# A change to a kernel

A Trainium2 kernel in raw Bass. Each change is traced through the code before it is run; then its result is given, and at the end why.

## The inputs

From the reference program:

~~~python
D_MODEL = 1024
BATCH = 1
SEQ = 512
DEPTH = 1
GRID_W = 64
CTX_LEN = 256
NA_HEADS = 8
NA_HEAD_DIM = 64
NA_WIDTH = NA_HEADS * NA_HEAD_DIM
NA_KH = 8
NA_KW = 16
NA_QB_W = 16
NA_KB_W = NA_QB_W + NA_KW
NA_NCB = GRID_W // NA_QB_W
HG_HEADS = 4
HG_DK = 128
HG_WIDTH = HG_HEADS * HG_DK
HG_CHUNK = 64
MIX_WIDTH = NA_WIDTH + HG_WIDTH
IN_COLS = 3 * NA_WIDTH + 5 * HG_WIDTH
PEER_HEADS = 8
PEER_NKEYS = 128
PEER_EXPERTS = PEER_NKEYS * PEER_NKEYS
PEER_TOPK = 16
PEER_DQ = 256
PEER_BLOCK = 128
N_MOD = 6
EPS = 1e-6
DEPTH_2 = 2
N_MEM = 256
HEAD_DIM = 64
N_MEM_HEADS = 4
MEM_WIDTH = N_MEM_HEADS * HEAD_DIM
CONV_WIDTH = D_MODEL - MEM_WIDTH
CONV_K = 3
N_Q_HEADS = CONV_WIDTH // HEAD_DIM
N_KV_HEADS = 4
GROUP = N_Q_HEADS // N_KV_HEADS
Q_WIDTH = N_Q_HEADS * HEAD_DIM
KV_WIDTH = N_KV_HEADS * HEAD_DIM
A_PROJ = 3 * CONV_WIDTH + MEM_WIDTH
B_PROJ = Q_WIDTH + MEM_WIDTH
WINDOW = 128
BLOCK = 128
REL_BUCKETS = 32
REL_MAX_DIST = 128
N_A = DEPTH_2 // 2
N_B = DEPTH_2 - N_A
def setup_inputs(seed=0):
    out = dict(first_inputs(seed))
    for name, value in second_inputs(seed + 1).items():
        if name != "x":
            out[name + "_2"] = value
    return out
def setup_inputs(seed=0):
    import zlib
    import numpy as np
    out = dict(_drawn_inputs(seed))
    spreads = {}
    factors = {'b_mod': 3.397,
     'norm1': 3.205,
     'na_rpb': 8.0,
     'hg_lb': 3.259,
     'hg_norm': 4.134,
     'kv_norm_2': 6.553,
     'b_sinks_2': 8.0,
     'mem_norm_2': 8.0}
    for name, (base, spread) in spreads.items():
        noise = np.random.default_rng([zlib.crc32(name.encode()), seed]).standard_normal(out[name].shape)
        drawn = base * np.exp(spread * noise) if base else spread * noise
        out[name] = jnp.asarray(drawn.astype(out[name].dtype))
    for name, factor in factors.items():
        out[name] = (out[name] * factor).astype(out[name].dtype)
    return out
~~~

## The kernel

This version passes the check below. Parts that the changes do not touch are left out, as marked.

~~~python
from contextlib import ExitStack
import numpy as np
import concourse.bass as bass
from concourse import mybir
from concourse.alu_op_type import AluOpType as ALU
ACT = mybir.ActivationFunctionType
AX = mybir.AxisListType
F32 = mybir.dt.float32
F32R = mybir.dt.float32r
U32 = mybir.dt.uint32
ds = bass.ds
P = 128
D, T, L, MEM = 1024, 512, 256, 256
KC = D // P
TT, LT = T // P, L // P
# ... lines 16 to 19 left out
HG_H, DK = 4, 128
CH = 128
NCH = T // CH
LEVELS = 7
# ... lines 24 to 42 left out
class Chain:
    def __init__(self, engine, sem):
        self.engine, self.sem, self.done, self.turn = engine, sem, 0, 0
# ... lines 46 to 49 left out
    def loop(self, i, per):
        self.before, self.per, self.turn, self.done = self.done, per, i * per + self.done, 0
    def end(self, turns):
        assert self.done == self.per, (self.done, self.per)
        self.done, self.turn = self.before + turns * self.per, 0
def program(nc, io, out):
    whole = ExitStack()
    def sb(name, shape, dt=F32, on=whole):
        return on.enter_context(nc.sbuf_tensor(name, shape, dt))
    def sem(name):
        return whole.enter_context(nc.semaphore(name))
    ps = whole.enter_context(nc.psum_tensor("ps", [P, 8, 512], F32))
# ... lines 62 to 64 left out
    hT = sb("hT", [P, KC, T])
# ... lines 66 to 74 left out
    wslot = wring[:, :].rearrange("p (s k n) -> p s k n", s=6, k=KC)
    SLOTS = 6
    w_landed = [sem(f"w_landed{u}") for u in range(SLOTS)]
    mm_done = [sem(f"mm_done{u}") for u in range(SLOTS)]
    evacuated = [sem(f"evacuated{u}") for u in range(SLOTS)]
    landed, turns, left = [0] * SLOTS, [1] * SLOTS, [1] * SLOTS
# ... lines 81 to 83 left out
        for dst, src in pieces:
            sp.dma_start(dst, src).then_inc(w_landed[u], 16)
    def weights_in(pe, u, it, pieces=1):
        pe.wait_ge(w_landed[u], 16 * (landed[u] + pieces * (it + 1)))
    def project(pe, u, it, bank, rhs, pieces=1):
# ... lines 89 to 101 left out
    hi_ready = [sem(f"hi_ready{u}") for u in range(SPLIT)]
    split_done = [sem(f"split_done{u}") for u in range(SPLIT)]
    rhs_hi_ready, rhs_ready = sem("rhs_hi_ready"), sem("rhs_ready")
# ... lines 105 to 109 left out
    def load_split(sp, u, t, *pieces):
        sp.wait_ge(split_done[u], splits[u] + t)
        sp.nop(nofuse=True)
        for dst, src in pieces:
            sp.dma_start(dst, src).then_inc(w_landed[u], 16)
    def split_hi(act, parts, u, t, pieces=1):
        weights_in(act, u, t, pieces)
        act.wait_ge(mm_done[u], turns[u] + t)
        act.activation(parts[0][:, u, :, :], wslot[:, u, :, :], ACT.Copy).then_inc(hi_ready[u], 1)
    def split_lo(dve, parts, u, t):
        dve.wait_ge(hi_ready[u], his[u] + t + 1)
        dve.tensor_tensor(parts[1][:, u, :, :], wslot[:, u, :, :], parts[0][:, u, :, :].bitcast(F32), ALU.subtract).then_inc(split_done[u], 1)
    def rhs_hi(act, parts, src):
        for k in range(KC):
            act.activation(parts[2][:, k, :], src[:, k, :], ACT.Copy).then_inc(rhs_hi_ready, 1)
    def rhs_lo(dve, parts, src):
        for k in range(KC):
            dve.wait_ge(rhs_hi_ready, rhs_chunks[0] + k + 1)
            dve.tensor_tensor(parts[3][:, k, :], src[:, k, :], parts[2][:, k, :].bitcast(F32), ALU.subtract).then_inc(rhs_ready, 1)
    def product(pe, parts, u, t, bank, hi, lo, n=KC, chunk_in=None):
# ... lines 130 to 137 left out
        mm.then_inc(mm_done[u], 1)
# ... lines 139 to 146 left out
    norm_squared, norm_summed, norm_meaned, norm_rooted, norm_scaled, norm_chain = [sem(f"norm_{s}") for s in ("squared", "summed", "meaned", "rooted", "scaled", "chain")]
    norms = dict(parts=0, scaled=0)
    def rms_block(name, parts, eps):
        base, scaled_before = norms["parts"], norms["scaled"]
        with ExitStack() as local:
            sq = sb(f"{name}_sq", [P, KC, T], on=local)
            with nc.Block() as block:
                @block.scalar
                def _(act):
                    done = scaled_before
                    for n, (src, N, outs) in enumerate(parts, base):
                        if n > base:
                            act.wait_ge(norm_summed, n)
                        for h in range(2):
                            act.activation(sq[:, 4 * h:4 * h + 4, 0:N], src[:, 4 * h:4 * h + 4, :], ACT.Square).then_inc(norm_squared, 1)
# ... lines 162 to 180 left out
                def _(dve):
                    link = Chain(dve, norm_chain)
                    link.done = base
                    for n, (src, N, outs) in enumerate(parts, base):
# ... lines 185 to 188 left out
                        for dst, gain, shift in outs:
                            for k in range(KC):
                                dve.scalar_tensor_tensor(dst[:, k, :], src[:, k, :], gain(k), rstd[:, 0:N], ALU.mult, ALU.mult).then_inc(norm_scaled, 1)
        norms["parts"] += len(parts)
        norms["scaled"] += KC * sum(len(outs) for _, _, outs in parts)
    att_scored, att_logit_ready, att_exp_ready, att_prob_ready, att_turned, att_pT_ready, att_weighted = [
        sem(f"att_{x}") for x in ("scored", "logit_ready", "exp_ready", "prob_ready", "turned", "pT_ready", "weighted")]
    att_units = [1]
    class Attention:
# ... lines 198 to 206 left out
        def end(self, turns):
            att_units[0] += self.n * turns
# ... lines 209 to 274 left out
    def att_act(act, a, i, after=lambda v: None):
        for u in range(a.n + a.lag):
# ... lines 277 to 283 left out
            if u >= a.lag:
# ... lines 285 to 288 left out
                act.activation(a.pT[:, v % 2, 0:n], turn_bank(a, v)[:, 0:n],
                               ACT.Copy).then_inc(att_pT_ready, 1)
# ... lines 291 to 301 left out
    lb = sb("lb", [P, 2, 2, HG_H])
    ctx_mem = ExitStack()
    with ctx_mem:
        ctxT = sb("ctxT", [P, KC, L], on=ctx_mem)
        na_stack = ctx_mem.enter_context(ExitStack())
        na_bias = sb("na_bias", [P, NA_H, 16, GRID_W], on=na_stack)
        with ExitStack() as local:
# ... lines 309 to 320 left out
            consts_in, rows_in, rpb_in = sem("consts_in"), sem("rows_in"), sem("rpb_in")
            tok_in = [sem(f"tok_in{n}") for n in range(TT + 2 * LT)]
            rows_turned, silu_ready = sem("rows_turned"), sem("silu_ready")
            x_turned, x_ready = sem("x_turned"), sem("x_ready")
            rpb_turned, rpb_ready, rpb_spread, bias_ready = sem("rpb_turned"), sem("rpb_ready"), sem("rpb_spread"), sem("bias_ready")
            scr_written, bias_in = sem("scr_written"), sem("bias_in")
            na_zero, setup_v, cT_ready = sem("na_zero"), sem("setup_v"), sem("cT_ready")
# ... lines 328 to 330 left out
            with nc.Block() as block:
                @block.sync
                def _(sp):
                    for dst, name in ((ident, "ident"), (spread, "spread"), (inbucket, "inbucket"), (farmask, "farmask"), (ones, "ones")):
                        sp.dma_start(dst[:, :], io["const_" + name]).then_inc(consts_in, 16)
# ... lines 336 to 340 left out
                    for n in range(TT + 2 * LT):
                        src, r = ((io["x"], n) if n < TT else (io["ctx"], n - TT) if n < TT + LT else (io["mem"], n - TT - LT))
                        sp.dma_start(tok[:, n, :], src[r * P:(r + 1) * P, :]).then_inc(tok_in[n], 16)
# ... lines 344 to 364 left out
                def _(pe):
                    for u in range(SLOTS):
                        pe.sem_inc(mm_done[u], 1)
                        pe.sem_inc(evacuated[u], 1)
                    for u in range(SPLIT):
                        pe.sem_inc(split_done[u], 1)
                    for credit in (att_scored, att_logit_ready, att_exp_ready, att_prob_ready, att_turned, att_pT_ready, att_weighted):
                        pe.sem_inc(credit, 1)
# ... lines 373 to 392 left out
                    with pe.Fori(0, 6 * KC // 2 // MS) as i:
                        for u in range(MS):
# ... lines 395 to 399 left out
                            mm.then_inc(mm_done[u], 1)
                @block.scalar
                def _(act):
                    act.wait_ge(cT_ready, 1)
                    act.activation(cT[:, :, :], cT[:, :, :], ACT.Silu).then_inc(silu_ready, 1)
                @block.vector
                def _(dve):
# ... lines 407 to 417 left out
                    for g, (t0, k) in enumerate(groups):
                        dve.wait_ge(x_turned, g + 1)
                        dst = (xT[:, k, :] if t0 == 0 else (ctxT if t0 == TT else memT)[:, k:k + 2, :].rearrange("p k n -> p (k n)"))
                        dve.tensor_copy(dst, ps[:, g % 4, :]).then_inc(x_ready, 1)
                    for u in range(MS):
                        dve.wait_ge(mm_done[u], turns[u] + 6 * KC // 2 // MS)
# ... lines 424 to 439 left out
        with ExitStack() as local:
# ... lines 441 to 446 left out
            evac_qkv, pair_out, mask_in, na_v = sem("na_evac"), sem("na_pair_out"), sem("na_mask_in"), sem("na_chain")
# ... lines 448 to 457 left out
            with nc.Block() as block:
                @block.sync
                def _(sp):
                    sp.dma_start(colmask[:, :], io["const_colmask"]).then_inc(mask_in, 16)
                    with sp.Fori(0, PAIRS) as i:
                        for u in range(3):
                            load_weights(sp, u, i, (wslot[:, u, :, :], weights(io["w_in"], i * P + u * NA_H * DH)))
                @block.tensor
                def _(pe):
                    pe.sem_inc(evac_qkv, 5)
                    pe.sem_inc(pair_out, 1)
                    with pe.Fori(0, PAIRS) as i:
                        pe.wait_ge(att_logit_ready, a.at(i))
                        pe.wait_ge(evac_qkv, 5 * i + 5)
                        for u, (bank, rhs) in enumerate([(ps[:, 0, :], hT), (ps[:, 1, :], hT)]):
                            weights_in(pe, u, i)
                            for k in range(KC):
                                mm = pe.matmul(bank, wslot[:, u, k, :], rhs[:, k, :], start=k == 0, stop=k == KC - 1)
                            if u == 0:
                                mm.then_inc(mm_done[0], 1)
                        for k in range(KC):
                            mm = pe.matmul(ps[:, 2, 0:L], wslot[:, 1, k, :], ctxT[:, k, :], start=k == 0, stop=k == KC - 1)
                        mm.then_inc(mm_done[1], 1)
                        weights_in(pe, 2, i)
                        for t in range(TT + LT):
                            src, c = (hT, t) if t < TT else (ctxT, t - TT)
                            bank = ps[:, 3, t * P:(t + 1) * P] if t < TT else ps[:, 2, L + c * P:L + (c + 1) * P]
                            for k in range(KC):
                                mm = pe.matmul(bank, src[:, k, c * P:(c + 1) * P], wslot[:, 2, k, :], start=k == 0, stop=k == KC - 1)
                        mm.then_inc(mm_done[2], 1)
# ... lines 488 to 490 left out
                def _(act):
                    with act.Fori(0, PAIRS) as i:
                        act.wait_ge(att_weighted, a.at(i))
                        act.wait_ge(mm_done[0], turns[0] + i + 1)
                        act.activation(qT[:, :], ps[:, 0, :], ACT.Copy, scale=DH ** -0.5).then_inc(evac_qkv, 1)
                        act.wait_ge(mm_done[2], turns[2] + i + 1)
                        act.activation(kT[:, T:T + L], ps[:, 2, 0:L], ACT.Copy).then_inc(evac_qkv, 1)
                        act.activation(v[:, TT:TT + LT, :].rearrange("p t n -> p (t n)"), ps[:, 2, L:2 * L], ACT.Copy).then_inc(evac_qkv, 1)
                        att_act(act, a, i)
                        act.wait_ge(att_weighted, a.at(i) + a.n)
                        act.activation(yT[:, i, :], ps[:, 6, :], ACT.Copy).then_inc(pair_out, 1)
                @block.vector
                def _(dve):
# ... lines 504 to 506 left out
                    with dve.Fori(0, PAIRS) as i:
                        link.loop(i, att_links(a) + 1)
# ... lines 509 to 512 left out
                        dve.wait_ge(mm_done[1], turns[1] + i + 1)
                        dve.tensor_copy(kT[:, 0:T], ps[:, 1, :]).then_inc(evac_qkv, 1)
                        dve.wait_ge(mm_done[2], turns[2] + i + 1)
                        dve.tensor_copy(v[:, 0:TT, :].rearrange("p t n -> p (t n)"), ps[:, 3, :]).then_inc(evac_qkv, 1)
                        att_dve(dve, a, i, link, zeros)
                    link.end(PAIRS)
            end_ring(3, PAIRS)
            a.end(PAIRS)
        na_stack.close()
        with ExitStack() as local:
# ... lines 523 to 525 left out
            gate = sb("hg_gate", [P, T], on=local)
            v = sb("hg_v", [P, TT + LT, P], on=local)
            f = sb("hg_f", [P, 2, T + L], on=local)
            key = sb("hg_key", [P, 2, T + L], on=local)
            b = sb("hg_b", [P, 2, T + L], on=local)
            cut = sb("hg_cut", [P, LEVELS, T], on=local)
            kd = sb("hg_kd", [P, T + L], on=local)
            eb = sb("hg_eb", [P, 2, T], on=local)
            qe = sb("hg_qe", [P, 2, T], on=local)
            kdT = sb("hg_kdT", [P, TT + LT, P], on=local)
            masked = sb("hg_masked", [P, 2, LEVELS + 1, CH], on=local)
            at_ = sb("hg_at", [P, 2, NCH, CH], on=local)
# ... lines 538 to 546 stand in the diff
                                                                       sem("hg_meaned"), sem("hg_rooted"), sem("hg_head_done"))
            COL0 = 3 * NA_H * DH
            HW = HG_H * DK
            order = [list(range(NCH)), list(range(NCH))[::-1]]
            last_of = [lambda c: c * CH + CH - 1, lambda c: c * CH]
            def halves(x, n, d):
                half = CH >> (n + 1)
                y = x.rearrange("p (b e j) -> p b e j", e=2, j=half)
                lo, hi = y[:, :, 0, :], y[:, :, 1, :]
                return (hi, lo, lo[:, :, half - 1:half]) if d == 0 else (lo, hi, hi[:, :, 0:1])
            with nc.Block() as block:
                @block.sync
                def _(sp):
# ... lines 560 to 593 stand in the diff
                                pe.wait_ge(kdT_ready, 4 * i + 2)
                            for t in range(TT + LT):
                                mm = pe.transpose(ps[:, 4 + t // 4, t % 4 * P:(t % 4 + 1) * P], kd[:, t * P:(t + 1) * P], ident[:, :])
                            mm.then_inc(turned, 1)
                            pe.wait_ge(kdT_ready, 4 * i + 2 * d + 2)
                            if d:
                                pe.wait_ge(states_ready, 2 * i + 1)
                            for c in order[d][:-1]:
                                pe.matmul(ps[:, 6, c * P:(c + 1) * P], kdT[:, c, :], v[:, c, :], start=True, stop=True)
                            c = order[d][-1]
# ... lines 604 to 610 stand in the diff
                                pe.wait_ge(masked_ready, 8 * i + max(n - 1, 0) + 1)
                                for l in range(LEVELS + 1):
# ... lines 613 to 620 stand in the diff
                                mm = pe.matmul(ps[:, 7, c * CH:(c + 1) * CH], state[:, d, c, :], qe[:, d, c * CH:(c + 1) * CH], start=False, stop=d == 1)
# ... lines 622 to 656 stand in the diff
                    dve.wait_ge(lb_ready, 1)
# ... lines 658 to 670 stand in the diff
                        link(last)
                        dve.tensor_scalar(key[:, :, :], f[:, :, :], -1.0, 1.0, ALU.mult, ALU.add).then_inc(gates, 1)
                        dve.wait_ge(logs, i + 1)
                        for d in range(2):
                            go_ctx = go[:, 1, 0:1].broadcast_to([P, L])
                            flip = (lambda x: x) if d == 0 else (lambda x: x[:, ::-1])
                            dve.tensor_tensor_scan(flip(b[:, d, 0:T]), flip(go[:, d, :]), flip(f[:, d, 0:T]), 0.0, ALU.mult, ALU.add)
                            last = dve.tensor_tensor_scan(flip(b[:, d, T:T + L]), go_ctx, flip(f[:, d, T:T + L]), 0.0, ALU.mult, ALU.add)
                        link(last)
                        for d in range(2):
                            b4 = b[:, d, 0:T].rearrange("p (c j) -> p c j", j=CH)
                            end = b4[:, :, CH - 1:CH] if d == 0 else b4[:, :, 0:1]
                            ctx_end = b[:, d, T + L - 1:T + L] if d == 0 else b[:, d, T:T + 1]
                            if d:
                                dve.wait_ge(turned, 2 * i + 1)
                            dve.tensor_tensor(kd[:, 0:T].rearrange("p (c j) -> p c j", j=CH), end.broadcast_to([P, NCH, CH]), b4, ALU.subtract)
                            dve.tensor_tensor(kd[:, T:T + L], ctx_end.broadcast_to([P, L]), b[:, d, T:T + L], ALU.subtract).then_inc(args, 1)
                            if d:
                                dve.wait_ge(multiplied, 8 * i + 4)
                            for l in range(LEVELS):
                                bq, bk, mid = halves(b[:, d, 0:T], l, d)
                                oq, ok, _ = halves(cut[:, l, :], l, d)
# ... lines 693 to 695 left out
                            last.then_inc(args, 1)
                            dve.wait_ge(exps, 6 * i + 3 * d + 1)
                            dve.tensor_tensor(kd[:, :], kd[:, :], key[:, d, :], ALU.mult).then_inc(kd_ready, 1)
                            dve.wait_ge(exps, 6 * i + 3 * d + 2)
                            dve.tensor_tensor(qe[:, d, :], eb[:, d, :], q[:, :], ALU.mult)
                            dve.wait_ge(exps, 6 * i + 3 * d + 3)
                            for l in range(LEVELS):
                                oq, ok, _ = halves(cut[:, l, :], l, d)
# ... lines 704 to 707 left out
                            last.then_inc(cuts, 1)
                            dve.wait_ge(states_summed, 2 * i + d + 1)
                            c0 = order[d][0]
                            link(dve.tensor_copy(state[:, d, c0, :], ps[:, 6, order[d][-1] * P:(order[d][-1] + 1) * P]))
                            for n, c in enumerate(order[d][:-1]):
                                nxt = order[d][n + 1]
                                e = last_of[d](c)
                                ins = dve.scalar_tensor_tensor(state[:, d, nxt, :], state[:, d, c, :], eb[:, d, e:e + 1],
                                                               ps[:, 6, c * P:(c + 1) * P], ALU.mult, ALU.add)
                                if n < NCH - 2:
                                    link(ins)
                            ins.then_inc(states_ready, 1)
                            for c in range(NCH):
                                n = NCH * d + c
                                dve.wait_ge(multiplied, 8 * i + n + 1)
                                link(dve.tensor_tensor(masked[:, n % 2, :, :].rearrange("p l t -> p (l t)"), ps[:, 2 * (n % 2):2 * (n % 2) + 2, :].rearrange("p b n -> p (b n)"),
                                                       pairs[:, d, :, :].rearrange("p l t -> p (l t)"), ALU.mult))
                                dve.tensor_reduce(at_[:, d, c, :], masked[:, n % 2, :, :].rearrange("p l t -> p t l"), AX.X, ALU.add).then_inc(masked_ready, 1)
                        dve.wait_ge(summed, i + 1)
                        dve.tensor_scalar(rstd[:, :], ps[:, 6, :], 1.0 / DK, EPS1, ALU.mult, ALU.add).then_inc(meaned, 1)
                        dve.wait_ge(rooted, i + 1)
# ... lines 729 to 735 stand in the diff
        with ExitStack() as local:
            parts = split_buffers(local, name)
            with nc.Block() as block:
                @block.sync
                def _(sp):
                    with sp.Fori(0, turns_) as i:
                        for u in range(per):
                            load_split(sp, u, i, *tiles(u, i * (per * P) + u * P))
                @block.tensor
                def _(pe):
                    for u in range(per):
                        product(pe, parts, u, 0, ps[:, u, :], parts[2], parts[3], chunk_in=rhs_in(pe) if u == 0 else None)
                    with pe.Fori(1, turns_) as i:
# ... lines 749 to 751 left out
                def _(act):
                    rhs_hi(act, parts, yT)
                    with act.Fori(0, turns_) as i:
# ... lines 755 to 757 left out
                def _(dve):
                    def add(u, i):
                        projected(dve, u, i)
                        x = xT[:, ds(i * per + u, 1), :].rearrange("p a t -> p (a t)")
                        if gate is None:
                            dve.tensor_tensor(x, ps[:, u, :], x, ALU.add).then_inc(evacuated[u], 1)
                        else:
                            dve.scalar_tensor_tensor(x, ps[:, u, :], gate(i * per + u), x, ALU.mult, ALU.add).then_inc(evacuated[u], 1)
# ... lines 766 to 768 left out
                    with dve.Fori(1, turns_) as i:
# ... lines 770 to 775 left out
    plain = lambda w: (lambda u, c0: [(wslot[:, u, :, :], weights(w, c0))])
    residual_block("wo", KC, plain(io["w_out"]), 1, lambda j: mod[:, ds(j + 2 * KC, 1), 0])
    rms_block("n2", [(xT, T, [(hT, lambda k: gain2[:, k:k + 1], lambda k: mod[:, 3 * KC + k, 0:1])])], [EPS1])
    with ExitStack() as local:
# ... lines 780 to 807 left out
        h_turned, h_left = sem("pe_h_turned"), sem("pe_h_left")
        with nc.Block() as block:
            @block.tensor
            def _(pe):
                for t in range(TT):
                    if t >= 2:
                        pe.wait_ge(h_left, t - 1)
                    for k in range(KC):
                        mm = pe.transpose(ps[:, 2 * (t % 2) + k // 4, k % 4 * P:(k % 4 + 1) * P], hT[:, k, t * P:(t + 1) * P], ident[:, :])
                    mm.then_inc(h_turned, 1)
            @block.scalar
            def _(act):
                for t in range(TT):
                    act.wait_ge(h_turned, t + 1)
                    act.activation(htok[:, t, :], ps[:, 2 * (t % 2):2 * (t % 2) + 2, :].rearrange("p b n -> p (b n)"), ACT.Copy).then_inc(h_left, 1)
        land = [sem(f"pe_land{k}") for k in range(RING)]
        dot_done, v_used, gelu_done, wgt_done, diag_done, added = (sem("pe_dot_done"), sem("pe_v_used"), sem("pe_gelu_done"),
                                                            sem("pe_wgt_done"), sem("pe_diag_done"), sem("pe_added"))
        keys_in, keys_turned, q_ready, scored, s_ready, top_done = (sem("pe_keys_in"), sem("pe_keys_turned"), sem("pe_q_ready"),
                                                            sem("pe_scored"), sem("pe_s_ready"), sem("pe_top_done"))
        soft_arg, soft_exp, idx_ready, pe_v, iota_in = sem("pe_soft_arg"), sem("pe_soft_exp"), sem("pe_idx_ready"), sem("pe_chain"), sem("pe_iota_in")
# ... lines 829 to 837 left out
        with nc.Block() as block:
            @block.sync
            def _(sp):
                sp.dma_start(iota16[:, :], io["const_iota16"]).then_inc(iota_in, 16)
                def load_head(r, head):
# ... lines 843 to 845 left out
                    sp.dma_start(keys[:, :, :], io["keys"][ds(head * (2 * P), 2 * P), :].rearrange("(s k) d -> k s d", s=2)).then_inc(keys_in, 16)
# ... lines 847 to 869 left out
            def _(pe):
                def route(r):
                    pe.wait_ge(q_ready, r * 3)
                    for side in range(2):
# ... lines 874 to 876 left out
                        mm.then_inc(mm_done[side], 1)
# ... lines 878 to 896 left out
                pe.sem_inc(v_used, CREDIT)
# ... lines 898 to 904 left out
            def _(act):
                def route(r):
                    for side in range(2):
                        act.wait_ge(mm_done[side], turns[side] + r + 1)
                        act.activation(qT[:, side, :], ps[:, 4 + side, :], ACT.Copy).then_inc(q_ready, 1)
                    act.wait_ge(keys_turned, r + 1)
                    act.activation(keysT[:, :, :].rearrange("p s n -> p (s n)"), ps[:, 6, 0:2 * P], ACT.Copy).then_inc(q_ready, 1)
                    act.wait_ge(scored, r + 1)
                    act.wait_ge(top_done, r)
                    for side in range(2):
                        act.activation(s[:, side, :, :].rearrange("p t n -> p (t n)"), ps[:, 6 + side, :], ACT.Copy).then_inc(s_ready, 1)
                def route_exp(r):
                    act.wait_ge(soft_arg, r + 1)
                    act.activation(soft[:, :, :], soft[:, :, :], ACT.Exp).then_inc(soft_exp, 1)
# ... lines 919 to 921 left out
                def diags(h, t):
                    act.wait_ge(wgt_done, h * TT + t + 1)
                    for k in range(TOPK):
                        n = t * TOPK + k
                        act.wait_ge(v_used, h * PER + (n + 1 + CREDIT - DIAGS))
                        act.activation(diag[:, k % DIAGS, :], ident[:, :], ACT.Copy, scale=wgt[:, n:n + 1]).then_inc(diag_done, 1)
# ... lines 928 to 943 left out
            def _(dve):
                link = Chain(dve, pe_v)
                tiles = [(side, t) for side in range(2) for t in range(TT)]
# ... lines 947 to 1016 left out
                dve.sem_inc(added, 2)
# ... lines 1018 to 1044 left out
        o_turned, o_left = sem("pe_o_turned"), sem("pe_o_left")
# ... lines 1046 to 1060 left out
    def memory_attention(name, layer, w_q, q0):
        PAIRS = 2
        with ExitStack() as local:
# ... lines 1064 to 1067 left out
            evac, pair_out, chain = sem(f"{name}_evac"), sem(f"{name}_pair_out"), sem(f"{name}_chain")
# ... lines 1069 to 1073 left out
            with nc.Block() as block:
# ... lines 1075 to 1080 left out
                def _(pe):
                    pe.sem_inc(pair_out, 1)
                    with pe.Fori(0, PAIRS) as i:
                        pe.wait_ge(att_logit_ready, a.at(i))
                        for u, rhs, n in ((0, hT, T), (1, memT, MEM)):
# ... lines 1086 to 1088 left out
                            mm.then_inc(mm_done[u], 1)
# ... lines 1090 to 1093 left out
                        mm.then_inc(mm_done[2], 1)
# ... lines 1095 to 1097 left out
                def _(act):
                    with act.Fori(0, PAIRS) as i:
                        act.wait_ge(att_weighted, a.at(i))
                        projected(act, 0, i)
                        act.activation(qT[:, :], ps[:, 0, :], ACT.Copy, scale=DH ** -0.5).then_inc(evac, 1)
                        att_act(act, a, i)
                        act.wait_ge(att_weighted, a.at(i) + a.n)
                        act.activation(yT[:, i + CONV // P, :], ps[:, 6, :], ACT.Copy).then_inc(pair_out, 1)
# ... lines 1106 to 1120 left out
    def feed_forward(name, layer):
# ... lines 1122 to 1127 left out
        TURNS = t0
        with ExitStack() as local:
# ... lines 1130 to 1134 left out
            hid_hi_ready, hid_ready = sem(f"{name}_hid_hi_ready"), sem(f"{name}_hid_ready")
            rows = slice(layer * D, (layer + 1) * D)
            with nc.Block() as block:
# ... lines 1138 to 1162 left out
                def _(act):
# ... lines 1164 to 1166 left out
                    for kind, f0, n, b, count in stages:
                        def turn(i, last):
                            t = i + b
                            if kind == "in":
                                for m in range(per):
                                    projected(act, 2 * m, t)
                                    act.activation(half[:, m, :], ps[:, 2 * m, :], ACT.Silu).then_inc(evacuated[2 * m], 1)
# ... lines 1174 to 1181 left out
                        end = b + count == TURNS
# ... lines 1183 to 1187 left out
                def _(dve):
# ... lines 1189 to 1191 left out
                    for kind, f0, n, b, count in stages:
# ... lines 1193 to 1211 left out
                        end = b + count == TURNS
# ... lines 1213 to 1383 left out
    with ExitStack() as local:
        rows = sb("out_rows", [P, TT, D], on=local)
        turned, rows_ready, stored = sem("out_turned"), sem("out_ready"), sem("out_stored")
# ... lines 1387 to 1450 left out
def kernel(**inputs):
# ... lines 1452 to 1455 left out
    for name, a in layout(inputs).items():
        arrays[f"in_{name}"] = a
        io[name] = nc.dram_tensor(f"in_{name}", a.shape, mybir.dt.from_np(a.dtype), kind="ExternalInput").ap()
# ... lines 1459 to 1462 left out
~~~

## The check

Each version is built for the chip and then run in the instruction-level simulator with its race detector on. The run must end, and the outputs must be finite and agree with the reference within bounds. A version can fail by a data race, a semaphore race, a deadlock, NaN or inf, wrong values, a read of memory that it has not written, or a refusal by the build. The simulator fills memory that was never written with NaN and refuses most reads of bytes that still belong to an earlier tile.

## Change 1, to the kernel above

~~~diff
--- before.py
+++ after.py
@@ -538,9 +538,13 @@
             state = sb("hg_state", [P, 2, NCH, P], on=local)
             cur = sb("hg_cur", [P, 5], on=local)
             sq = sb("hg_sq", [P, T], on=local)
+            next_q = sb("hg_next_q", [P, T], on=local)
+            next_f = sb("hg_next_f", [P, 2, T + L], on=local)
+            next_v = sb("hg_next_v", [P, TT + LT, P], on=local)
+            next_g = sb("hg_next_g", [P, T], on=local)
             consts_in, hg_v, lb_ready = sem("hg_consts_in"), sem("hg_chain"), sem("hg_lb_ready")
             HG_LINKS = 1 + 1 + 1 + 2 * (1 + (NCH - 2) + NCH) + 2
-            evac_hg, gates, logs, args, exps, cuts = sem("hg_evac"), sem("hg_gates"), sem("hg_logs"), sem("hg_args"), sem("hg_exps"), sem("hg_cuts")
+            staged, v_copied, gates, logs, args, exps, cuts = sem("hg_staged"), sem("hg_v_copied"), sem("hg_gates"), sem("hg_logs"), sem("hg_args"), sem("hg_exps"), sem("hg_cuts")
             multiplied, masked_ready, kd_ready, turned, kdT_ready, states_summed = (sem("hg_multiplied"), sem("hg_masked_ready"), sem("hg_kd_ready"),
                                                                            sem("hg_turned"), sem("hg_kdT_ready"), sem("hg_states_summed"))
             states_ready, read_out, squared, summed, meaned, rooted, head_done = (sem("hg_states_ready"), sem("hg_read_out"), sem("hg_squared"), sem("hg_summed"),
@@ -560,34 +564,42 @@
                     sp.dma_start(pairs[:, :, :, :].rearrange("p a l t -> p (a l t)"), io["const_pairs"]).then_inc(consts_in, 16)
                     sp.dma_start(go[:, :, :].rearrange("p a t -> p (a t)"), io["const_go"]).then_inc(consts_in, 16)
                     with sp.Fori(0, HG_H) as i:
-                        for u in range(5):
+                        for u in (0, 1, 3, 4, 2):
                             load_weights(sp, u, i, (wslot[:, u, :, :], weights(io["w_in"], i * DK + (COL0 + u * HW))))
+                STAGED = 8
                 @block.tensor
                 def _(pe):
-                    pe.sem_inc(head_done, 1)
-                    pe.sem_inc(masked_ready, 1)
-                    with pe.Fori(0, HG_H) as i:
-                        pe.wait_ge(head_done, i + 1)
-                        for u, bank in ((0, 0), (1, 1), (2, 2)):
-                            weights_in(pe, u, i)
+                    def project_rows(r, u, bank, ctx):
+                        weights_in(pe, u, r)
+                        for k in range(KC):
+                            mm = pe.matmul(bank, wslot[:, u, k, :], hT[:, k, :], start=k == 0, stop=k == KC - 1)
+                        if ctx is not None:
                             for k in range(KC):
-                                mm = pe.matmul(ps[:, bank, :], wslot[:, u, k, :], hT[:, k, :], start=k == 0, stop=k == KC - 1)
-                            if u:
-                                for k in range(KC):
-                                    mm = pe.matmul(ps[:, 3, (u - 1) * L:u * L], wslot[:, u, k, :], ctxT[:, k, :], start=k == 0, stop=k == KC - 1)
-                            mm.then_inc(mm_done[u], 1)
-                        weights_in(pe, 3, i)
-                        for t in range(TT + LT):
+                                mm = pe.matmul(ctx, wslot[:, u, k, :], ctxT[:, k, :], start=k == 0, stop=k == KC - 1)
+                        mm.then_inc(mm_done[u], 1)
+                    def project_v(r, tiles):
+                        for t in tiles:
+                            if t == 0:
+                                weights_in(pe, 3, r)
                             src, c = (hT, t) if t < TT else (ctxT, t - TT)
-                            bank = ps[:, 4, t * P:(t + 1) * P] if t < TT else ps[:, 5, c * P:(c + 1) * P]
+                            bank = ps[:, 7, t * P:(t + 1) * P] if t < TT else ps[:, 5, L + c * P:L + (c + 1) * P]
                             for k in range(KC):
                                 mm = pe.matmul(bank, src[:, k, c * P:(c + 1) * P], wslot[:, 3, k, :], start=k == 0, stop=k == KC - 1)
-                        mm.then_inc(mm_done[3], 1)
-                        weights_in(pe, 4, i)
-                        for k in range(KC):
-                            mm = pe.matmul(ps[:, 6, :], wslot[:, 4, k, :], hT[:, k, :], start=k == 0, stop=k == KC - 1)
-                        mm.then_inc(mm_done[4], 1)
-                        pe.wait_ge(evac_hg, 4 * i + 4)
+                            if t == TT + LT - 1:
+                                mm.then_inc(mm_done[3], 1)
+                    def project_q_forward(r):
+                        project_rows(r, 0, ps[:, 0, :], None)
+                        project_rows(r, 1, ps[:, 1, :], ps[:, 3, 0:L])
+                    def project_g(r):
+                        pe.wait_ge(staged, STAGED * r + 5)
+                        project_rows(r, 4, ps[:, 7, :], None)
+                    def project_backward(r):
+                        pe.wait_ge(staged, STAGED * r + 6)
+                        project_rows(r, 2, ps[:, 7, :], ps[:, 5, L:2 * L])
+                    def head(i, more):
+                        if more:
+                            project_q_forward(i + 1)
+                        pe.wait_ge(head_done, i + 1)
                         for d in range(2):
                             pe.wait_ge(kd_ready, 2 * i + d + 1)
                             if d:
@@ -604,7 +616,13 @@
                             for t in range(LT):
                                 mm = pe.matmul(ps[:, 6, c * P:(c + 1) * P], kdT[:, TT + t, :], v[:, TT + t, :], start=t == 0, stop=t == LT - 1)
                             mm.then_inc(states_summed, 1)
+                            if more and d == 0:
+                                project_v(i + 1, [0, 1])
+                            if more and d == 1:
+                                project_backward(i + 1)
                             pe.wait_ge(cuts, 2 * i + d + 1)
+                            if more and d == 0:
+                                pe.wait_ge(staged, STAGED * (i + 1) + 3)
                             for c in range(NCH):
                                 n = NCH * d + c
                                 tok_ = slice(c * CH, (c + 1) * CH)
@@ -613,8 +631,14 @@
                                     lhs, rhs = (cut[:, l, tok_], cut[:, l, tok_]) if l < LEVELS else (key[:, d, tok_], q[:, tok_])
                                     mm = pe.matmul(ps[:, 2 * (n % 2) + l // 4, (l % 4) * P:(l % 4 + 1) * P], lhs, rhs, start=True, stop=True)
                                 mm.then_inc(multiplied, 1)
+                                if more and d == 0:
+                                    project_v(i + 1, [c + 2])
+                            if more and d == 0:
+                                project_g(i + 1)
                         pe.wait_ge(masked_ready, 8 * i + 9)
                         pe.wait_ge(states_ready, 2 * i + 2)
+                        if more:
+                            pe.wait_ge(staged, STAGED * (i + 1) + STAGED)
                         for c in range(NCH):
                             for d in range(2):
                                 pe.matmul(ps[:, 7, c * CH:(c + 1) * CH], v[:, c, :], at_[:, d, c, :], start=d == 0, stop=False)
@@ -622,35 +646,84 @@
                         mm.then_inc(read_out, 1)
                         pe.wait_ge(squared, i + 1)
                         pe.matmul(ps[:, 6, :], ones[:, :], sq[:, :], start=True, stop=True).then_inc(summed, 1)
+                    pe.sem_inc(head_done, 1)
+                    pe.sem_inc(masked_ready, 1)
+                    pe.sem_inc(read_out, 1)
+                    project_q_forward(0)
+                    project_v(0, range(TT + LT))
+                    project_g(0)
+                    project_backward(0)
+                    with pe.Fori(0, HG_H - 1) as i:
+                        head(i, True)
+                    head(HG_H - 1, False)
                 @block.scalar
                 def _(act):
-                    act.activation(lb[:, 0, :, :], lb[:, 0, :, :], ACT.Sigmoid).then_inc(lb_ready, 1)
-                    with act.Fori(0, HG_H) as i:
+                    def stage_rows(r, u, dst, src, ctx_dst=None):
+                        act.wait_ge(mm_done[u], turns[u] + r + 1)
+                        act.activation(dst, src, ACT.Copy).then_inc(staged, 1)
+                        if ctx_dst is not None:
+                            act.activation(ctx_dst, ps[:, 3, 0:L] if u == 1 else ps[:, 5, L:2 * L], ACT.Copy).then_inc(staged, 1)
+                    def stage_q(r):
+                        stage_rows(r, 0, next_q[:, :], ps[:, 0, :])
+                    def stage_forward(r):
+                        stage_rows(r, 1, next_f[:, 0, 0:T], ps[:, 1, :], next_f[:, 0, T:])
+                    def stage_v(r):
+                        stage_rows(r, 3, next_v[:, 0:TT, :].rearrange("p t n -> p (t n)"), ps[:, 7, :],
+                                   next_v[:, TT:, :].rearrange("p t n -> p (t n)"))
+                    def stage_g(r):
+                        stage_rows(r, 4, next_g[:, :], ps[:, 7, :])
+                    def stage_backward(r):
+                        stage_rows(r, 2, next_f[:, 1, 0:T], ps[:, 7, :], next_f[:, 1, T:])
+                    def decays(i, d):
+                        act.wait_ge(args, 4 * i + 2 * d + 1)
+                        act.activation(kd[:, :], kd[:, :], ACT.Exp).then_inc(exps, 1)
+                        act.activation(eb[:, d, :], b[:, d, 0:T], ACT.Exp).then_inc(exps, 1)
+                    def cut_decays(i, d):
+                        act.wait_ge(args, 4 * i + 2 * d + 2)
+                        act.activation(cut[:, :, :], cut[:, :, :], ACT.Exp).then_inc(exps, 1)
+                    def turned_keys(i, d):
+                        act.wait_ge(turned, 2 * i + d + 1)
+                        if d:
+                            act.wait_ge(states_summed, 2 * i + 1)
+                        act.activation(kdT[:, 0:TT, :].rearrange("p t n -> p (t n)"), ps[:, 4, :], ACT.Copy).then_inc(kdT_ready, 1)
+                        act.activation(kdT[:, TT:, :].rearrange("p t n -> p (t n)"), ps[:, 5, 0:LT * P], ACT.Copy).then_inc(kdT_ready, 1)
+                    def head(i, more):
+                        act.activation(q[:, :], next_q[:, :], ACT.Silu)
+                        act.activation(f[:, :, :], next_f[:, :, :], ACT.Sigmoid).then_inc(gates, 1)
                         act.wait_ge(head_done, i + 1)
-                        act.wait_ge(mm_done[0], turns[0] + i + 1)
-                        act.activation(q[:, :], ps[:, 0, :], ACT.Silu).then_inc(evac_hg, 1)
-                        act.wait_ge(mm_done[4], turns[4] + i + 1)
-                        act.activation(gate[:, :], ps[:, 6, :], ACT.Silu).then_inc(evac_hg, 1)
-                        for d in range(2):
-                            act.activation(f[:, d, 0:T], ps[:, 1 + d, :], ACT.Sigmoid)
-                        act.activation(f[:, :, T:T + L], ps[:, 3, :].rearrange("p (d n) -> p d n", d=2), ACT.Sigmoid).then_inc(gates, 1)
+                        act.activation(gate[:, :], next_g[:, :], ACT.Silu)
                         act.wait_ge(gates, 2 * i + 2)
                         act.activation(f[:, :, :], f[:, :, :], ACT.Ln).then_inc(logs, 1)
-                        for d in range(2):
-                            act.wait_ge(args, 4 * i + 2 * d + 1)
-                            act.activation(kd[:, :], kd[:, :], ACT.Exp).then_inc(exps, 1)
-                            act.activation(eb[:, d, :], b[:, d, 0:T], ACT.Exp).then_inc(exps, 1)
-                            act.wait_ge(args, 4 * i + 2 * d + 2)
-                            act.activation(cut[:, :, :], cut[:, :, :], ACT.Exp).then_inc(exps, 1)
-                            act.wait_ge(turned, 2 * i + d + 1)
-                            if d:
-                                act.wait_ge(states_summed, 2 * i + 1)
-                            act.activation(kdT[:, 0:TT, :].rearrange("p t n -> p (t n)"), ps[:, 4, :], ACT.Copy).then_inc(kdT_ready, 1)
-                            act.activation(kdT[:, TT:, :].rearrange("p t n -> p (t n)"), ps[:, 5, 0:LT * P], ACT.Copy).then_inc(kdT_ready, 1)
-                        act.wait_ge(read_out, i + 1)
+                        decays(i, 0)
+                        if more:
+                            stage_q(i + 1)
+                        cut_decays(i, 0)
+                        if more:
+                            stage_forward(i + 1)
+                        turned_keys(i, 0)
+                        if more:
+                            act.wait_ge(v_copied, i + 1)
+                            stage_v(i + 1)
+                        decays(i, 1)
+                        if more:
+                            stage_g(i + 1)
+                        cut_decays(i, 1)
+                        turned_keys(i, 1)
+                        if more:
+                            stage_backward(i + 1)
+                        act.wait_ge(read_out, i + 2)
                         act.activation(sq[:, :], ps[:, 7, :], ACT.Square).then_inc(squared, 1)
                         act.wait_ge(meaned, i + 1)
                         act.activation(rstd[:, :], rstd[:, :], ACT.Sqrt).then_inc(rooted, 1)
+                    act.activation(lb[:, 0, :, :], lb[:, 0, :, :], ACT.Sigmoid).then_inc(lb_ready, 1)
+                    stage_q(0)
+                    stage_forward(0)
+                    stage_v(0)
+                    stage_g(0)
+                    stage_backward(0)
+                    with act.Fori(0, HG_H - 1) as i:
+                        head(i, True)
+                    head(HG_H - 1, False)
                 @block.vector
                 def _(dve):
                     link = Chain(dve, hg_v)
@@ -658,13 +731,12 @@
                     link(dve.tensor_scalar(lb[:, 1, :, :], lb[:, 0, :, :], -1.0, 1.0, ALU.mult, ALU.add))
                     lbs = lb[:, :, :, :].rearrange("p e d h -> p (e d) h")
                     dve.wait_ge(consts_in, 32)
-                    with dve.Fori(0, HG_H) as i:
-                        link.loop(i, HG_LINKS)
+                    def head(i):
                         dve.tensor_copy(cur[:, 0:4], lbs[:, :, ds(i, 1)].rearrange("p a h -> p (a h)"))
                         link(dve.tensor_copy(cur[:, 4:5], vA[:, ds(i + ROWS_A["hg_norm"], 1)]))
-                        dve.wait_ge(mm_done[3], turns[3] + i + 1)
-                        dve.tensor_copy(v[:, 0:TT, :].rearrange("p t n -> p (t n)"), ps[:, 4, :]).then_inc(evac_hg, 1)
-                        dve.tensor_copy(v[:, TT:, :].rearrange("p t n -> p (t n)"), ps[:, 5, 0:LT * P]).then_inc(evac_hg, 1)
+                        dve.wait_ge(read_out, i + 1)
+                        dve.wait_ge(staged, STAGED * i + 5)
+                        dve.tensor_copy(v[:, :, :], next_v[:, :, :]).then_inc(v_copied, 1)
                         dve.wait_ge(gates, 2 * i + 1)
                         for d in range(2):
                             last = dve.tensor_scalar(f[:, d, :], f[:, d, :], cur[:, 2 + d:3 + d], cur[:, d:d + 1], ALU.mult, ALU.add)
@@ -729,7 +801,11 @@
                         link(dve.reciprocal(rstd[:, :], rstd[:, :]))
                         link(dve.scalar_tensor_tensor(sq[:, :], ps[:, 7, :], cur[:, 4:5], rstd[:, :], ALU.mult, ALU.mult))
                         dve.tensor_tensor(yT[:, ds(i + NA_H * DH // P, 1), :].rearrange("p a t -> p (a t)"), sq[:, :], gate[:, :], ALU.mult).then_inc(head_done, 1)
-                    link.end(HG_H)
+                    with dve.Fori(0, HG_H - 1) as i:
+                        link.loop(i, HG_LINKS)
+                        head(i)
+                    link.end(HG_H - 1)
+                    head(HG_H - 1)
             end_ring(5, HG_H)
     def residual_block(name, n, tiles, pieces, gate):
         per, turns_ = SPLIT, n // SPLIT
~~~

### Trace

1. The hunks in order.
 - Allocation: adds SBUF `next_q`, `next_f`, `next_v`, `next_g` (2, 6, 3 and 2 KiB a partition). `evac_hg` goes; `staged` and `v_copied` come.
 - Sync: load order of slots becomes 0, 1, 3, 4, 2. `STAGED = 8`.
 - PE: projections become helpers on banks 0, 1, 3, 7 and 5[256:512], run one head ahead; new waits on `staged`; `read_out` gets a credit; the last head is peeled off the loop.
 - ACT: copies each projection to a `next_*` buffer (`staged`), then forms `q`, `f`, `gate` from those.
 - DVE: copies `next_v` to `v` (`v_copied`), waits on `read_out` and `staged`; last head peeled.

2. Allocation. Growth is 13 KiB a partition. Several whole-kernel tensors are among the left-out lines, so the total cannot be formed. Operands: ACT reads PSUM and writes fp32 SBUF, DVE copies SBUF to SBUF; both are legal.

3. Load order. PE meets slots as `project_q_forward` (0, 1), `project_v` (3), `project_g` (4), `project_backward` (2), the order in which sync loads them. Each slot gets one `mm_done` per head, r = 0..3, so the four turns passed to `end_ring(5, HG_H)` still match. `project_v` waits for its weights only at t = 0, which covers tiles 1 to 5.

4. Count of `staged`. Per head ACT emits q (1), forward (2, 3), v (4, 5), g (6), backward (7, 8). PE waits for 8r+5 before g, 8r+6 before backward, 8(i+1)+3 before the pair products, and 8(i+1)+8 before the read-out. All agree with ACT's order.

5. Can PE and ACT block each other? Head 0, d = 0: ACT passes `args` 1, stages q(1), passes `args` 2, stages forward(1), turns keys at `turned` 1, and waits for `v_copied` 1, which DVE gave at its start. `stage_v(1)` needs `mm_done[3]`, set after the fourth pair product by `project_v(i + 1, [c + 2])` with c = 3. PE reached those after `staged` 11, already emitted. `project_g(1)` waits for 13, which `stage_v` supplies. d = 1: `args` 3 comes from DVE after the d = 0 masks; `stage_g` needs `mm_done[4]`, already issued; `project_backward(1)` waits for 14, from `stage_g`. `stage_backward` gives 16 and the read-out proceeds. Head 3 has no `more` and skips these. No cycle.

6. Banks 0, 1, 3. `project_q_forward(i + 1)` opens head i. Do DVE's mask reads of head i-1 still run there? `pe.wait_ge(masked_ready, 8 * i + 9)` at the end of the earlier head closes it. For head 0, do the staging reads of head 0 still run? `project_g(0)` waited for `staged` 5, past 3. The pair products then wait for `staged` 8(i+1)+3 before overwriting.

7. Banks 7 and 5. `project_v(i + 1, [0, 1])` writes bank 7 after `head_done` i+1, so DVE's last read of bank 7 is over. In head 0 bank 7 was last read by `stage_backward(0)`; PE has waited for `kd_ready` 1, which DVE gives only after `gates` 1, and ACT increments that after the staging copies. Bank 5 holds turned keys in columns 0:256 and context projections in 256:512. The Trainium skill's PSUM page makes two engines on one bank and quadrant a collision even at disjoint columns. Tiles 4 and 5 come after `kdT_ready` 4i+2; the d = 1 transposes come after `staged` 8(i+1)+5; backward comes after `kdT_ready` 4i+4; the next head's transposes come after `staged` 8(i+1)+8. Each PE write follows the ACT read. Starts on neighbouring slices clear bits only of finished groups.

8. DVE and the removed waits. `v` is overwritten after `read_out` i+1 (credit 1 plus i read-outs), so the former read-out is over. `next_v` is read after `staged` 8i+5 and rewritten after `v_copied` i+1. ACT now writes `q` and `f` before `head_done` i+1, but it has already passed `read_out` of the former head, which follows every pair product and `cuts`; DVE's reads of `f` ended before `args`. ACT's own test became `read_out` i+2, equal to the credit plus i+1. `gate` is still written after `head_done`.

9. The chain. `link.end(HG_H - 1)` sets the base to the links before the loop plus 3 × 24 (`HG_LINKS` = 3 + 2·7 + 2 = 19, so 3 × 19; the 24 is wrong), and the peeled head continues from it. The new `v` copy is not linked, so the per-turn count is unchanged. `ds(3, 1)` with a plain integer is a static slice.

10. ACT reading its own output. `head(i)` opens with `act.activation(q[:, :], next_q[:, :], ACT.Silu)` and `act.activation(f[:, :, :], next_f[:, :, :], ACT.Sigmoid)`, with no wait in front. Who orders those reads after the copies that ACT itself issued? Strict FIFO starts these reads after the copies; it does not show that the copies have landed. The Trainium skill's VectorE page measured same-engine read-after-write as stale without a semaphore, and names a ScalarE accumulator output used as the next op's `scale` too. That case is not a streamed input, but it shows that ACT's queue order is not data visibility. The DVE code links every such pair.

11. Which copies are covered? In the first head ACT's wait for `mm_done[4]` follows PE's wait for `staged` 5, so q, forward and v have landed. Its wait for `mm_done[2]` follows `staged` 6, so `next_g` has landed. `stage_backward(0)` then writes `next_f[:, 1, 0:T]` (`staged` 7) and `next_f[:, 1, T:]` (`staged` 8). After it come the loop entry, the Silu on `next_q`, and the Sigmoid over all of `next_f`. No ACT wait stands between. No printed line makes loop entry a wait for ACT's writes.

12. Later heads. `stage_backward(i + 1)` is followed by `act.wait_ge(read_out, i + 2)`, and PE issues that read-out only after `staged` 8(i+1)+8. For i = 0 that is 16, so the copies for head 1 have landed before head 1's Sigmoid. Heads 1, 2 and 3 are closed this way. Only head 0's read of `next_f[:, 1, :]` is open, and it is open on every schedule, since nothing in the program orders it.

13. Weighing. Banks, counts, slots and the cross-engine waits hold. The one fault is ACT's Sigmoid of head 0 reading 768 columns of `next_f` that the preceding ACT copies wrote, with no wait on `staged` 8. A race detector that does not take queue order for completion reports it at once, before any wrong value reaches an output. What remains uncertain is whether the detector holds ACT to this rule as strictly as the linked DVE code suggests. The forecast is a data race on `hg_next_f`.

Verdict before the run: it fails with a data race (chance of passing: 30 in 100).

### Result

The version failed with a data race.

~~~text
RaceCondition: Single-core race (core 0)
READ(hg_next_f) without proper synchronization with prior op WRITE(hg_next_f) which is Activation instruction #114, but this READ is only synchronized with Activation instructions through #113.
Prior Instruction I-1728 : ACT Activation wait:S[mm_done2]>=14 out=[dt.float32@hg_next_f_set+768:[[1536, 128], [1, 512]]] in=[dt.float32@ps_set+3584:[[4096, 128], [1, 512]], 0, 1, 0] func=ActivationFunctionType.Copy  update:S[hg_staged]++1
Current Instruction I-1736 : ACT Activation out=[dt.float32@hg_f_set:[[1536, 128], [1, 1536]]] in=[dt.float32@hg_next_f_set:[[1536, 128], [1, 1536]], 0, 1, 0] func=ActivationFunctionType.Sigmoid  update:S[hg_gates]++1
~~~

## Trying a fix

Step 11 found this fault. READ I-1736 is head 0's Sigmoid; WRITE I-1728, Activation #114, is the first copy of `stage_backward(0)`, into `hg_next_f` from column 768. Synchronization reaches only #113, so ACT needs `staged` at 8i+8 before reading any staging buffer.

~~~diff
--- before.py
+++ after.py
@@ -689,4 +689,5 @@
                         act.activation(kdT[:, TT:, :].rearrange("p t n -> p (t n)"), ps[:, 5, 0:LT * P], ACT.Copy).then_inc(kdT_ready, 1)
                     def head(i, more):
+                        act.wait_ge(staged, STAGED * i + STAGED)
                         act.activation(q[:, :], next_q[:, :], ACT.Silu)
                         act.activation(f[:, :, :], next_f[:, :, :], ACT.Sigmoid).then_inc(gates, 1)
~~~

ACT has issued exactly 8i+8 `staged` increments when head i opens, so the wait covers both backward copies and cannot block. Later heads already have that order through `read_out`, including the peeled one. No increment, link or byte is added. What remains is a second fault in banks 5 and 7 or in a left-out line that the first one hid; the waits recounted in steps 6 to 8 make that unlikely. Chance of passing: 87 in 100.

The patched version passed the check.

The run confirms that a wait on `staged` closes the race, and that the race hid no second fault that the check sees; no chip ran it. It cures the fault. "before reading any staging buffer" is too wide: by step 11 `next_q` and `next_g` had landed, and later heads were ordered. The wait also holds head 0's Silu behind the backward copies. One wait for 8 after `stage_backward(0)`, before the loop, would do on the printed lines.

## Why change 1 failed

The rule comes from the message: on one engine, issue order does not count as synchronization between a write and a later read. Before the change no such pair stood here: ACT formed `q`, `f` and `gate` straight from PSUM, and its waits on `mm_done` covered PE's writes.

Whether a chip is harmed is unsettled: the case that step 10 cites had no op between, and here the Silu stands between.

The trace in hindsight. The forecast was right. Steps 10 to 12 decided it, and they hold: no wait before the Sigmoid, `staged` 6 covering only through `next_g`, and head 0 alone open. Step 9's "3 × 24" was corrected there to 3 × 19.

Step 10's "The DVE code links every such pair" rests partly on left-out lines. Step 2 could not form the space total; the patched version builds with the same buffers.

The doubt in step 13, whether the detector holds ACT to this rule, is settled: it does. The closings of steps 3 to 9 on banks, counts and deadlock gain support, since the patched version adds only one wait and passes. The trace named no second fault, and the run showed none.

To carry over. When a change splits one evacuation into a copy and a later read of that copy on the same engine, look for a wait between them, direct or through another engine, that covers every copy the read takes in, and check the first trip apart from the loop, since waits at the end of a trip do not protect the prologue.
